# A change to a kernel

A Trainium2 kernel in Tile for eight cores. Each change is traced through the code before it is run; then its result is given, and at the end why.

## The inputs

From the reference program:

~~~python
D_MODEL = 1024
BATCH = 1
SEQ = 256
DEPTH = 2
RG_WIDTH = 512
RG_HEADS = 8
RG_HEAD_DIM = RG_WIDTH // RG_HEADS
RG_CONV = 4
RG_C = 8.0
SB_HEADS = 8
SB_HEAD_DIM = 64
SB_WIDTH = SB_HEADS * SB_HEAD_DIM
SB_QBLOCK = 128
AB_IN = 2 * RG_WIDTH + 3 * SB_WIDTH
AB_MIX = RG_WIDTH + SB_WIDTH
S5_WIDTH = 512
S5_GROUP = 16
S5_GROUPS = S5_WIDTH // S5_GROUP
S5_STATE = 64
MOBA_HEADS = 4
MOBA_HEAD_DIM = 128
MOBA_WIDTH = MOBA_HEADS * MOBA_HEAD_DIM
MOBA_BLOCK = 256
MOBA_TOPK = 3
MOBA_QCHUNK = 32
CD_IN = S5_WIDTH + 3 * MOBA_WIDTH
CD_MIX = S5_WIDTH + MOBA_WIDTH
FFN_HIDDEN = ((8 * D_MODEL + 3 * 256 - 1) // (3 * 256)) * 256
N_EVEN = (DEPTH + 1) // 2
N_ODD = DEPTH // 2
EPS = 1e-6
kernel_name = "hybrid_rglru_stickbreak_s5_moba"
~~~

The reference program's inputs, by name, type and shape, before any split over the cores:

~~~text
x: bfloat16 [1, 256, 1024]
ab_norm: bfloat16 [1, 1024]
ab_w_in: bfloat16 [1, 1024, 2560]
ab_conv_w: bfloat16 [1, 4, 1, 512]
ab_conv_b: bfloat16 [1, 512]
ab_gate_a_w: bfloat16 [1, 8, 64, 64]
ab_gate_a_b: bfloat16 [1, 8, 64]
ab_gate_x_w: bfloat16 [1, 8, 64, 64]
ab_gate_x_b: bfloat16 [1, 8, 64]
ab_lambda: bfloat16 [1, 512]
ab_w_out: bfloat16 [1, 1024, 1024]
cd_norm: bfloat16 [1, 1024]
cd_w_in: bfloat16 [1, 1024, 2048]
cd_lam_re: bfloat16 [1, 32, 64]
cd_lam_im: bfloat16 [1, 32, 64]
cd_log_dt: bfloat16 [1, 32]
cd_b_re: bfloat16 [1, 32, 64, 16]
cd_b_im: bfloat16 [1, 32, 64, 16]
cd_c_re: bfloat16 [1, 32, 16, 64]
cd_c_im: bfloat16 [1, 32, 16, 64]
cd_d: bfloat16 [1, 512]
cd_glu_w: bfloat16 [1, 512, 512]
cd_glu_b: bfloat16 [1, 512]
cd_w_out: bfloat16 [1, 1024, 1024]
ffn_norm: bfloat16 [2, 1024]
ffn_w_gate: bfloat16 [2, 1024, 2816]
ffn_w_up: bfloat16 [2, 1024, 2816]
ffn_w_down: bfloat16 [2, 2816, 1024]
final_norm: bfloat16 [1024]
~~~

## The kernel

This version passes the check below.

~~~python
import contextlib
import math
import numpy as np
from concourse import mybir
import concourse.bass as bass
BF = mybir.dt.bfloat16
FH = mybir.dt.float16
F32 = mybir.dt.float32
ACT = mybir.ActivationFunctionType
OP = mybir.AluOpType
AX = mybir.AxisListType
A = ("core_a", "core_b", "hbm")
EPS = 1e-6
RND = 12582912.0
GC = math.sqrt(2.0 / math.pi)
def input_shard_spec():
    return {
        "ab_conv_w": (None, None, None, A),
        "ab_conv_b": (None, A),
        "ab_gate_a_w": (None, A, None, None),
        "ab_gate_a_b": (None, A, None),
        "ab_gate_x_w": (None, A, None, None),
        "ab_gate_x_b": (None, A, None),
        "ab_lambda": (None, A),
        "ab_w_out": (None, None, A),
        "cd_norm": (None, A),
        "cd_lam_re": (None, A, None),
        "cd_lam_im": (None, A, None),
        "cd_log_dt": (None, A),
        "cd_b_re": (None, A, None, None),
        "cd_b_im": (None, A, None, None),
        "cd_c_re": (None, A, None, None),
        "cd_c_im": (None, A, None, None),
        "cd_d": (None, A),
        "cd_w_out": (None, None, A),
        "ffn_norm": (None, A),
        "ffn_w_gate": (None, None, A),
        "ffn_w_up": (None, None, A),
        "ffn_w_down": (None, None, A),
        "final_norm": (A,),
    }
def kernel(tc, ins, outs):
    nc = tc.nc
    out = outs[0]
    V, S, G, T = nc.vector, nc.scalar, nc.gpsimd, nc.tensor
    with (
        tc.sbuf_pool(name="sb", bufs=1) as pool,
        tc.sbuf_pool(name="scr", bufs=18) as scr,
        tc.psum_pool(name="ps", bufs=7) as pp,
        tc.psum_pool(name="pw", bufs=1) as pwp,
        tc.manual_schedule(engines={mybir.EngineType.PE, mybir.EngineType.Activation, mybir.EngineType.DVE, mybir.EngineType.Pool}),
    ):
        cnt = [0]
        def sb(shape, dt=F32, name=None):
            cnt[0] += 1
            return pool.tile(shape, dt, name=name or f"t{cnt[0]}", tag=f"g{cnt[0]}")
        def sc(shape, dt=F32):
            cnt[0] += 1
            return scr.tile(shape, dt, name=f"s{cnt[0]}", tag="s")
        def ps(dt=F32):
            cnt[0] += 1
            return pp.tile([128, 512 if dt == F32 else 1024], dt, name=f"p{cnt[0]}", tag="ps")
        def act(o, i, f, **kw):
            return S.activation(o, i, f, **kw)
        def stt(o, a, s, b, op0, op1, eng=None, **kw):
            return (eng or V).scalar_tensor_tensor(o, a, s, b, op0, op1, **kw)
        def ts(o, a, s1, s2, op0, op1=None, eng=None):
            if op1 is None:
                return (eng or V).tensor_scalar(o, a, s1, None, op0)
            return (eng or V).tensor_scalar(o, a, s1, s2, op0, op1)
        def tt(o, a, b, op, eng=None):
            return (eng or V).tensor_tensor(o, a, b, op)
        ld = nc.sync.dma_start
        lda = nc.scalar.dma_start
        ldp = nc.gpsimd.dma_start
        xn = sb([128, 2, 1024], BF)
        rows = sb([24, 128], BF)
        abn = sb([8, 128], BF)
        rows64 = sb([16, 128], BF)
        wab = sb([128, 8, 5, 64], BF)
        wax = sb([128, 2, 64], BF)
        ldt4 = sb([1, 4], BF)
        lamr = sb([1, 64], BF)
        xo = sb([128, 2, 128], BF)
        wv = ins["ab_w_in"][0].rearrange("(k p) (s c) -> p k s c", p=128, s=5)
        ld(out=xn[:, 0, :], in_=ins["x"][0, 0:128, :])
        lda(out=abn[:], in_=ins["ab_norm"][0].rearrange("(k p) -> k p", p=128))
        pid = nc.sync.partition_id()
        lda(out=xn[:, 1, :], in_=ins["x"][0, 128:256, :])
        ident = sb([128, 128], BF)
        ones16 = sb([128, 128], BF)
        G.memset(ones16[:], 1.0)
        G.affine_select(ident[:], ones16[:], [[-1, 128]], OP.is_equal, 0.0, base=0, channel_multiplier=1)
        for s in range(5):
            ld(out=wab[:, :, s, :], in_=wv[:, :, s, bass.ds(pid * 64, 64)])
            if s == 1:
                ld(out=lamr[:], in_=ins["ab_lambda"][:, :])
                ld(out=rows64[6:7, 0:64], in_=ins["ab_gate_x_b"][0])
                ld(out=rows64[7:8, 0:64], in_=ins["cd_d"][:, :])
        ld(out=ldt4[:], in_=ins["cd_log_dt"][:, :])
        ldp(out=rows64[0:4, 0:64], in_=ins["ab_conv_w"][0, :, 0, :])
        ldp(out=wax[0:64, 0, :], in_=ins["ab_gate_a_w"][0, 0])
        ldp(out=wax[0:64, 1, :], in_=ins["ab_gate_x_w"][0, 0])
        ldp(out=rows64[4:5, 0:64], in_=ins["ab_conv_b"][:, :])
        ldp(out=rows64[5:6, 0:64], in_=ins["ab_gate_a_b"][0])
        lrow = sb([4, 128], BF)
        ld(out=lrow[0:2, :], in_=ins["cd_lam_re"][0].rearrange("(j g) n -> j (g n)", g=2))
        ld(out=lrow[2:4, :], in_=ins["cd_lam_im"][0].rearrange("(j g) n -> j (g n)", g=2))
        ld(out=xo[:], in_=ins["x"][0].rearrange("(i p) d -> p i d", p=128)[:, :, bass.ds(pid * 128, 128)])
        wo0 = sb([128, 8, 128], BF)
        wov = ins["ab_w_out"][0].rearrange("(h c p) n -> h p c n", h=2, p=64)
        ld(out=wo0[0:64], in_=wov[0])
        ld(out=wo0[64:128], in_=wov[1])
        wg, wu, wd = [], [], []
        for l in range(2):
            wg.append(sb([128, 8, 352], BF)), wu.append(sb([128, 8, 352], BF)), wd.append(sb([128, 8, 3, 128], BF))
        def ldg(l):
            v = ins["ffn_w_gate"][l].rearrange("(k p) c -> p k c", p=128)
            return [(wg[l][:, 4 * h:4 * h + 4], v[:, 4 * h:4 * h + 4]) for h in range(2)]
        def ldu(l):
            v = ins["ffn_w_up"][l].rearrange("(k p) c -> p k c", p=128)
            return [(wu[l][:, 4 * h:4 * h + 4], v[:, 4 * h:4 * h + 4]) for h in range(2)]
        def ldd(l):
            dv = ins["ffn_w_down"][l].rearrange("(c r) n -> c r n", c=8)
            return [
                (wd[l][:, :, 0:2, :], dv[:, 0:256, :].rearrange("c (m t) n -> m c t n", t=2)),
                (wd[l][0:96, :, 2, :], dv[:, 256:352, :].rearrange("c m n -> m c n")),
            ]
        def load(pairs):
            for o, i_ in pairs:
                ld(out=o, in_=i_)
        bre = sb([128, 2, 16], BF)
        bim = sb([128, 2, 16], BF)
        cri = sb([64, 2, 2, 64], BF)
        fgrow = sb([1, 128], BF)
        slopes = nc.inline_tensor(np.array([[-(2.0 ** (-2.0 * (c // 2 + 1)))] for c in range(8)], np.float32), name="nslopes")
        nsl1 = sb([1, 1])
        small = [
            (rows[4:6, :], ins["ffn_norm"][:, :]),
            (rows[6:7, :], ins["cd_norm"][:, :]),
            (rows[0:4, :], ins["cd_glu_b"][0].rearrange("(k p) -> k p", p=128)),
            (nsl1[:], slopes[bass.ds(pid, 1), 0:1]),
            (bre[:], ins["cd_b_re"][0].rearrange("(j g) n q -> (g n) j q", g=2)),
            (bim[:], ins["cd_b_im"][0].rearrange("(j g) n q -> (g n) j q", g=2)),
            (cri[:, 0, 0, :], ins["cd_c_re"][0].rearrange("g p n -> (g p) n")),
            (cri[:, 1, 0, :], ins["cd_c_im"][0].rearrange("g p n -> (g p) n")),
            (fgrow[:], ins["final_norm"][:].unsqueeze(0)),
        ]
        big = [*ldg(0), *ldu(0)]
        for n in range(4):
            ld(out=big[n][0], in_=big[n][1])
            for o, i_ in small[3 * n:3 * n + 3]:
                ld(out=o, in_=i_)
        wcd = sb([128, 8, 448], BF)
        cv = ins["cd_w_in"][0].rearrange("(k p) c -> p k c", p=128)
        def ldc(s):
            ld(out=wcd[:, :, 64 + 128 * s:192 + 128 * s], in_=cv[:, :, bass.ds(512 * (s + 1) + (pid // 2) * 128, 128)])
        glw = sb([128, 4, 512], BF)
        wo1 = sb([128, 8, 128], BF)
        def after(dst, src):
            G.tensor_copy(dst, src)
        onesb = sb([128, 512], BF)
        V.memset(onesb[:], 1.0)
        wps = pwp.tile([128, 512], F32, name="wps", tag="wps")
        def warm(n):
            for _ in range(n):
                T.matmul(wps[:], lhsT=onesb[:, 0:128], rhs=onesb[:], start=True, stop=True)
        warm(5)
        wrm = sb([1, 1])
        epsc = sb([128, 1])
        V.memset(epsc[:], EPS)
        mhalf = sb([128, 2])
        V.memset(mhalf[:], -0.5)
        spm = sb([1, 64])
        act(wrm[:], ident[0:1, 0:1], ACT.Softplus)
        ones32 = sb([128, 128])
        V.memset(ones32[:], 1.0)
        onesbig = sb([128, 384])
        V.memset(onesbig[:], 1.0)
        pbuf = sb([128, 385])
        V.memset(pbuf[:, 0:1], 1.0)
        w = sb([128, 384], FH)
        V.memset(w[:, 127:128], 0.0)
        V.memset(w[:, 383:384], 0.0)
        xrp = sb([128, 260], FH)
        V.memset(xrp[:, 0:4], 0.0)
        ident32 = sb([128, 128])
        V.tensor_copy(ident32[:], ident[:])
        ident16 = sb([128, 128], FH)
        V.tensor_copy(ident16[:], ident[:])
        vp = nc.vector.partition_id()
        id2 = sb([128, 64])
        ld4 = sb([1, 4])
        tt(id2[:], ident32[:, 0:64], ident32[:, 64:128], OP.add)
        def rstd_of(dst, msq):
            G.tensor_tensor(dst, msq, mhalf[:], OP.pow)
        def bcast(rs, eng=None):
            pr = ps()
            for i in range(2):
                T.matmul(pr[:, 128 * i:128 * i + 128], lhsT=rs[:, i:i + 1].broadcast_to([128, 128]), rhs=ident16[:], start=True, stop=True)
            rb = sb([128, 256])
            if eng is None:
                act(rb[:], pr[:, 0:256], ACT.Copy)
            else:
                V.tensor_copy(rb[:], pr[:, 0:256])
            return rb
        ssq0 = sb([128, 2])
        ssqb = sb([128, 1])
        junk = sb([128, 1024], BF)
        junk2 = sb([128, 1024], BF)
        pgab = ps(BF)
        T.transpose(pgab[:, 0:8], abn[:], ident[0:8, 0:8])
        warm(2)
        gab = sb([128, 8])
        V.tensor_copy(gab[:], pgab[:, 0:8])
        wc = sb([128, 4, 192], FH)
        cwc = sb([128, 4])
        pcw = ps(BF)
        hT = sb([128, 8, 256], FH)
        act(junk[:], xn[:, 0, :], ACT.Square, scale=1.0 / 32.0, accum_out=ssq0[:, 0:1])
        act(junk2[:, 512:1024], xn[:, 1, 512:1024], ACT.Square, scale=1.0 / 32.0, accum_out=ssqb[:])
        stt(junk2[:, 0:512], xn[:, 1, 0:512], 1.0 / 1024.0, xn[:, 1, 0:512], OP.mult, OP.mult, accum_out=ssq0[:, 1:2])
        r0 = sb([128, 2], FH)
        for k in range(8):
            pt = ps(BF)
            for i in range(2):
                T.transpose(pt[:, i * 128:i * 128 + 128], xn[:, i, 128 * k:128 * k + 128], ident[:])
            if k == 2:
                warm(1)
            if k == 5:
                T.transpose(pcw[:, 0:4], rows64[0:4, :], ident[0:4, 0:4])
            if k % 2:
                ts(hT[:, k, :], pt[:, 0:256], gab[:, k:k + 1], None, OP.mult)
            else:
                act(hT[:, k, :], pt[:, 0:256], ACT.Copy, scale=gab[:, k:k + 1])
            if k == 0:
                ts(ssq0[:], ssq0[:], EPS, None, OP.add)
                tt(ssq0[:, 1:2], ssq0[:, 1:2], ssqb[:], OP.add)
                rstd_of(r0[:], ssq0[:])
            if k == 1:
                V.tensor_copy(rows64[0:4, 64:128], rows64[0:4, 0:64])
            if k == 3:
                V.tensor_copy(wax[64:128, :, :], wax[0:64, :, :])
            if k == 5:
                V.tensor_copy(cwc[:], pcw[:, 0:4])
        act(spm[:], lamr[:], ACT.Softplus, scale=-1.0)
        for t_ in range(4):
            act(wc[:, t_, 0:64], id2[:], ACT.Copy, scale=cwc[:, t_:t_ + 1])
        act(wrm[:], ones32[0:1, 0:1], ACT.Exp)
        for t_ in range(4):
            ts(wc[:, t_, 64:192], wax[:].rearrange("p a b -> p (a b)"), cwc[:, t_:t_ + 1], None, OP.mult, eng=V if t_ < 2 else G)
        G.tensor_copy(ld4[:], ldt4[:])
        y0 = [sb([128, 8, 128], FH) for _ in range(2)]
        xs = [[sb([128, 8, 128], d) for _ in range(2)] for d in (FH, FH, BF)]
        sq = [sb([128, 8, 2]) for _ in range(4)]
        hal = [[sb([128, 8, 256], d) for _ in range(2)] for d in (FH, BF)]
        hlast = [[sb([128, 8, 128], d) for _ in range(2)] for d in (FH, BF)]
        y5 = sb([128, 8, 256], BF)
        ym = sb([128, 8, 128], BF)
        fin = [sb([128, 8, 128], BF) for _ in range(2)]
        allb = [*y0, *xs[0], *xs[1], *xs[2], *sq, *hal[0], *hal[1], *hlast[0], *hlast[1], y5, ym, *fin]
        hv = [slice(0, 128), slice(128, 256)]
        cc_cm = tc.collective(replica_groups=[list(range(8))], shared_outs=[b[:] for b in allb], sems=len(allb))
        es = contextlib.ExitStack()
        cc = es.enter_context(cc_cm)
        m01 = sb([128, 384])
        G.affine_select(m01[:, 0:128], onesbig[:, 0:128], [[-1, 128]], OP.is_ge, 0.0, base=127, channel_multiplier=-1)
        G.affine_select(m01[:, 128:384], onesbig[:, 128:384], [[-1, 256]], OP.is_ge, 0.0, base=127, channel_multiplier=-1)
        iot = sb([128, 69])
        G.iota(iot[:, 0:5], [[1, 5]], base=0, channel_multiplier=0, allow_small_or_imprecise_dtypes=True)
        G.iota(iot[:, 5:69], [[4, 64]], base=0, channel_multiplier=0, allow_small_or_imprecise_dtypes=True)
        dist = sb([128, 384])
        G.iota(dist[:], [[-1, 384]], base=128, channel_multiplier=1, allow_small_or_imprecise_dtypes=True)
        G.affine_select(dist[:], dist[:], [[-1, 384]], OP.is_ge, 1.0e30, base=128, channel_multiplier=1)
        wbz = sb([128, 2, 2, 4, 32], BF)
        cwz = sb([128, 3, 2, 4, 32], BF)
        c0z = sb([128, 2, 2, 32], BF)
        tpl = sb([128, 2, 4, 32], BF)
        pxg = ps()
        rb0 = None
        for k in range(8):
            if k == 4:
                rb0 = bcast(r0, V)
                p64 = sb([64, 8])
                pt = ps(BF)
                T.transpose(pt[0:64, 0:8], rows64[0:8, 0:64], ident[0:8, 0:8])
                V.tensor_copy(p64[:], pt[0:64, 0:8])
                cb16 = sb([64, 1], BF)
                V.tensor_copy(cb16[:], p64[0:64, 4:5])
            wk = wab[:, k, 0:2, :].rearrange("p a b -> p (a b)")
            T.matmul(pxg[:, 0:256], lhsT=wk, rhs=hT[:, k, :], start=k == 0, stop=k==7)
        pqk = ps()
        for k in range(8):
            wk = wab[:, k, 2:4, :].rearrange("p a b -> p (a b)")
            T.matmul(pqk[:, 0:256], lhsT=wk, rhs=hT[:, k, :], start=k == 0, stop=k == 7)
        pb = ps()
        T.matmul(pb[0:64, 0:1], lhsT=wax[0:64, 0, :], rhs=cb16[:], start=True, stop=True)
        T.matmul(pb[64:128, 0:1], lhsT=wax[0:64, 1, :], rhs=cb16[:], start=True, stop=True)
        T.matmul(pb[0:64, 2:3], lhsT=spm[:], rhs=ones32[0:1, 0:1], start=True, stop=True)
        tt(xrp[0:64, 4:260], pxg[0:64, 0:256], rb0[0:64], OP.mult)
        xrf = sc([64, 256])
        tt(xrf[:], pxg[0:64, 0:256], rb0[0:64], OP.mult)
        tt(xrp[64:128, 4:260], xrf[:], xrp[0:64, 4:260], OP.subtract)
        qT = sb([64, 256], FH)
        kT = sb([64, 256], FH)
        tt(kT[:][:, ::-1], pqk[64:128, 0:256], rb0[64:128], OP.mult)
        act(qT[:], pqk[0:64, 0:256], ACT.Copy)
        rib = sb([128, 1])
        sp4 = sb([64, 1])
        nsp4 = sb([64, 1])
        tt(rib[0:64], pb[0:64, 0:1], p64[0:64, 5:6], OP.add)
        tt(rib[64:128], pb[64:128, 0:1], p64[0:64, 6:7], OP.add)
        ts(rib[:], rib[:], 0.5, None, OP.mult)
        ts(sp4[:], pb[0:64, 2:3], 4.0, None, OP.mult)
        ts(nsp4[:], pb[0:64, 2:3], -4.0, None, OP.mult)
        pc1 = ps()
        pc2 = ps()
        for t_ in range(4):
            T.matmul(pc1[:, 0:256], lhsT=wc[:, t_, 64:192], rhs=xrp[:, 1 + t_:257 + t_], start=t_ == 0, stop=t_ == 3)
        gt = sc([64, 256])
        tt(gt[:], pxg[64:128, 0:256], rb0[64:128], OP.mult)
        r2 = sb([128, 2])
        ts(r2[:], r0[:], 1.0 / 16.0, None, OP.mult)
        g2 = sc([64, 256])
        stt(g2[:], gt[:], 0.044715, gt[:], OP.mult, OP.mult)
        stt(g2[:], g2[:], 1.0, gt[:], OP.add, OP.mult)
        rcol = sb([128, 2])
        V.tensor_copy(rcol[:], r0[:])
        pc = sb([128, 24])
        gcd, lre, lim = pc[:, 6:7], pc[:, 15:17], pc[:, 17:19]
        glb = pc[:, 0:4]
        gf = [pc[:, 4:5], pc[:, 5:6]]
        pz = ps()
        T.matmul(pz[:, 0:128], lhsT=qT[:, 0:128], rhs=kT[:, 128:256], start=True, stop=True)
        T.matmul(pz[:, 128:384], lhsT=qT[:, 128:256], rhs=kT[:, :], start=True, stop=True)
        for t_ in range(4):
            T.matmul(pc2[0:64, 0:256], lhsT=wc[:, t_, 0:64], rhs=xrp[:, 1 + t_:257 + t_], start=t_ == 0, stop=t_ == 3)
        pcv = ps(BF)
        T.transpose(pcv[:, 0:4], lrow[:], ident[0:4, 0:4])
        pl4 = ps()
        T.matmul(pl4[:, 0:4], lhsT=ones32[0:1, :], rhs=ld4[:], start=True, stop=True)
        pv = ps()
        for i in range(2):
            for k in range(8):
                T.matmul(pv[:, i * 64:i * 64 + 64], lhsT=hT[:, k, i * 128:i * 128 + 128], rhs=wab[:, k, 4, :], start=k == 0, stop=k == 7)
        warm(6)
        with es:
            sem_i = iter(cc.sems)
            def gather(dst, src):
                s = next(sem_i)
                inc = cc.remote_dma_broadcast_einops(dst, src, remote_sem=s, repeat="R p f -> S p R f")
                cc.wait_inc(s, inc, acquire=[dst])
            tri = sc([128, 256])
            act(tri[:], pc1[:, 0:256], ACT.Tanh, scale=0.5, bias=rib[:])
            thr, thi = tri[0:64], tri[64:128]
            thz = sc([128, 384])
            for b0, b1, i in ((0, 128, 0), (128, 384, 1)):
                act(thz[:, b0:b1], pz[:, b0:b1], ACT.Tanh, scale=r2[:, i:i + 1])
            ldt = sb([128, 2])
            plv = pl4[:, 0:4].rearrange("p (j g) -> p g j", g=2)
            V.tensor_copy(ldt[0:64, :], plv[0:64, 0, :])
            V.tensor_copy(ldt[64:128, :], plv[64:128, 1, :])
            V.tensor_copy(pc[:, 15:19], pcv[:, 0:4])
            av = sc([64, 256])
            act(av[:], thr, ACT.Exp, scale=nsp4[:], bias=nsp4[:])
            dt_ = sb([128, 2])
            act(dt_[:], ldt[:], ACT.Exp)
            tau = sc([64, 256])
            act(tau[:], thr, ACT.Tanh, scale=sp4[:], bias=sp4[:])
            keep = sc([128, 384])
            ts(keep[:], thz[:], -0.5, 0.5, OP.mult, OP.add)
            xcb = sc([128, 256])
            ts(xcb[64:128], pc2[0:64, 0:256], p64[:, 4:5], None, OP.add)
            th = sc([64, 256])
            act(th[:], g2[:], ACT.Tanh, scale=GC)
            lrk = sb([128, 2])
            phi = sb([128, 2])
            tmp = sb([128, 2])
            tt(lrk[:], lre, dt_[:], OP.mult, eng=G)
            tt(phi[:], lim, dt_[:], OP.mult, eng=G)
            ts(phi[:], phi[:], 1.0 / (2 * math.pi), None, OP.mult, eng=G)
            a2 = sc([64, 256])
            tt(a2[:], av[:], av[:], OP.mult, eng=G)
            V.tensor_tensor_scan(pbuf[:, 1:385], keep[:], m01[:], 1.0, OP.mult, OP.max)
            vv = sc([64, 256])
            stt(vv[:], a2[:], 1.0, tau[:], OP.add, OP.mult)
            sq_t = sc([64, 256])
            magk = sb([128, 2, 5])
            act(magk[:, :, 1], lrk[:], ACT.Exp)
            act(wrm[:], ones32[0:1, 0:1], ACT.Sqrt)
            act(sq_t[:], vv[:], ACT.Sqrt)
            m1 = sc([64, 256])
            for v in hv:
                tt(th[:, v], th[:, v], gt[:, v], OP.mult, eng=G)
                tt(th[:, v], th[:, v], gt[:, v], OP.add, eng=G)
            tt(w[:, 0:127][:, ::-1], pbuf[:, 1:128], pbuf[:, 2:129], OP.subtract)
            tt(w[:, 128:383][:, ::-1], pbuf[:, 129:384], pbuf[:, 130:385], OP.subtract)
            pw = ps(FH)
            for i in range(3):
                T.transpose(pw[:, 128 * i:128 * i + 128], w[:, 128 * i:128 * i + 128], ident16[:])
            bv = sc([64, 256])
            wT = sc([128, 384], FH)
            vr = sb([128, 128], FH)
            hs = sc([64, 256])
            pay0 = [sb([128, 128], FH) for _ in range(2)]
            py = [ps() for _ in range(2)]
            stt(m1[:], thi, 1.0, xcb[64:128], OP.add, OP.mult)
            tt(bv[:], m1[:], sq_t[:], OP.mult)
            for i in range(2):
                act(vr[:, 64 * i:64 * i + 64], pv[:, 64 * i:64 * i + 64], ACT.Copy, scale=rcol[:, i:i + 1])
            act(wT[:, 0:128], pw[:, 0:128], ACT.Copy)
            act(wT[:, 128:384], pw[:, 128:384], ACT.Copy)
            T.matmul(py[0][64:128, 0:128], lhsT=vr[:, 0:64], rhs=wT[:, 0:128], start=True, stop=True)
            T.matmul(py[1][64:128, 0:128], lhsT=vr[:, 0:64], rhs=wT[:, 128:256], start=True, stop=False)
            T.matmul(py[1][64:128, 0:128], lhsT=vr[:, 64:128], rhs=wT[:, 256:384], start=False, stop=True)
            for h in range(2):
                V.tensor_tensor_scan(hs[:, hv[h]], av[:, hv[h]], bv[:, hv[h]], hs[:, 127:128] if h else 0.0, OP.mult, OP.add)
                act(pay0[h][64:128, :], py[h][64:128, 0:128], ACT.Copy)
                stt(pay0[h][0:64, :], hs[:, hv[h]], 0.25, th[:, hv[h]], OP.mult, OP.mult)
                gather(y0[h][:], pay0[h][:])
            after(wcd[0:1, 0, 0:1], pay0[1][0:1, 0:1])
            ld(out=wcd[:, :, 0:64], in_=cv[:, :, bass.ds(pid * 64, 64)])
            ts(tmp[:], phi[:], RND, RND, OP.add, OP.subtract)
            tt(phi[:], phi[:], tmp[:], OP.subtract)
            for t_ in (c0z, wbz, cwz, tpl):
                G.memset(t_[:], 0.0)
            G.memset(magk[:, :, 0], 1.0)
            tt(magk[:, :, 2], magk[:, :, 1], magk[:, :, 1], OP.mult, eng=G)
            tt(magk[:, :, 3], magk[:, :, 2], magk[:, :, 1], OP.mult, eng=G)
            tt(magk[:, :, 4], magk[:, :, 2], magk[:, :, 2], OP.mult, eng=G)
            trig = sb([128, 2, 2, 69])
            magT = sb([128, 2, 2, 64])
            wbT = sb([128, 4, 128], BF)
            D = sb([128, 256])
            hglb = sb([128, 4])
            gfin = sb([128, 128])
            def bc(ap, n, ax):
                a = ap.unsqueeze(ax)
                sh = list(a.shape)
                sh[ax] = n
                return a.broadcast_to(sh)
            def s5_constants():
                a4 = sb([128, 2, 2, 69])
                rn = sb([128, 2, 2, 69])
                for j in range(2):
                    ts(a4[:, 0, j, :], iot[:], phi[:, j:j + 1], None, OP.mult)
                ts(a4[:, 1], a4[:, 0], 0.25, None, OP.add)
                ts(rn[:], a4[:], RND, RND, OP.add, OP.subtract)
                yield
                sl = [(slice(64 * g, 64 * g + 64), slice(16 * g, 16 * g + 16)) for g in range(2)]
                c2 = sb([128, 2, 2, 16])
                pv_ = pcri[:, 0:128].rearrange("p (r j g q) -> p r j g q", r=2, j=2, g=2)
                for s_, q_ in sl:
                    g = s_.start // 64
                    V.tensor_copy(c2[s_, 0], pv_[s_, 0, :, g, :])
                    ts(c2[s_, 1], pv_[s_, 1, :, g, :], -1.0, None, OP.mult)
                for s_, q_ in sl:
                    V.tensor_copy(c0z[s_, :, :, q_], c2[s_])
                yield
                tt(a4[:], a4[:], rn[:], OP.subtract)
                act(trig[:], a4[:], ACT.Sin, scale=2 * math.pi)
                sh = sb([128, 2])
                act(sh[:], phi[:], ACT.Sin, scale=math.pi)
                t4 = sb([128, 4])
                t2 = sb([128, 2])
                den = sb([128, 2])
                A_ = sb([128, 2, 2, 5])
                nn = sb([128, 4])
                F_ = sb([128, 2, 2])
                t5 = sb([128, 4])
                mag1 = magk[:, :, 1]
                yield
                tt(t4[:], pc[:, 15:19], pc[:, 15:19], OP.mult)
                tt(A_[:, 0], magk[:], trig[:, 1, :, 0:5], OP.mult)
                tt(sh[:], sh[:], sh[:], OP.mult)
                tt(A_[:, 1], magk[:], trig[:, 0, :, 0:5], OP.mult)
                stt(sh[:], sh[:], -2.0, mag1, OP.mult, OP.mult)
                tt(den[:], t4[:, 0:2], t4[:, 2:4], OP.add)
                V.tensor_copy(nn[:, 2:4], A_[:, 1, :, 1])
                stt(nn[:, 0:2], mag1, -1.0, sh[:], OP.add, OP.add)
                yield
                V.reciprocal(den[:], den[:])
                tt(t4[:], nn[:], pc[:, 15:19], OP.mult)
                tt(t5[:, 0:2], nn[:, 2:4], lre, OP.mult)
                tt(t5[:, 2:4], nn[:, 0:2], lim, OP.mult)
                tt(t2[:], t4[:, 0:2], t4[:, 2:4], OP.add)
                tt(t4[:, 0:2], t5[:, 0:2], t5[:, 2:4], OP.subtract)
                tt(F_[:, 0], t2[:], den[:], OP.mult)
                tt(F_[:, 1], t4[:, 0:2], den[:], OP.mult)
                def prods(src, lo, rev, eng):
                    pr = [sc([128, 2, 4, 16]) for _ in range(4)]
                    for ai in range(2):
                        ap = A_[:, ai, :, lo:lo + 4]
                        if rev:
                            ap = ap[:, :, ::-1]
                        for si in range(2):
                            tt(pr[2 * ai + si][:], bc(ap, 16, 3), bc(src[:, si], 4, 2), OP.mult, eng=eng)
                    return pr
                yield
                bb = sb([128, 2, 2, 16])
                m_ = sb([128, 2, 2, 16])
                n_ = sb([128, 2, 2, 16])
                for ri in range(2):
                    fb = bc(F_[:, ri], 16, 2)
                    tt(m_[:, ri], bre[:], fb, OP.mult)
                    tt(n_[:, ri], bim[:], fb, OP.mult)
                yield
                tt(bb[:, 0], m_[:, 0], n_[:, 1], OP.subtract)
                tt(bb[:, 1], n_[:, 0], m_[:, 1], OP.add)
                pb_ = prods(bb, 0, True, G)
                yield
                pc_ = prods(c2, 1, False, V)
                yield
                for s_, q_ in sl[:1]:
                    tt(wbz[s_, 0, :, :, q_], pb_[0][s_], pb_[3][s_], OP.subtract)
                    tt(wbz[s_, 1, :, :, q_], pb_[1][s_], pb_[2][s_], OP.add)
                yield
                act(wrm[:], ones32[0:1, 0:1], ACT.Exp)
                for s_, q_ in sl[1:]:
                    tt(wbz[s_, 0, :, :, q_], pb_[0][s_], pb_[3][s_], OP.subtract)
                    tt(wbz[s_, 1, :, :, q_], pb_[1][s_], pb_[2][s_], OP.add)
                for j in range(2):
                    ts(magT[:, :, j, :], onesbig[:, 0:128].rearrange("p (a b) -> p a b", a=2), magk[:, j, 4:5], None, OP.mult)
                V.memset(magT[:, :, :, 0:1], 0.0)
                ts(hglb[:], glb, 0.5, None, OP.mult)
                yield
                pt = ps(BF)
                for ri in range(2):
                    for j in range(2):
                        o_ = (ri * 2 + j) * 128
                        T.transpose(pt[:, o_:o_ + 128], wbz[:, ri, j].rearrange("p a b -> p (a b)"), ident[:])
                kp = ps()
                for j in range(2):
                    for ri in range(2):
                        T.matmul(kp[:, 32 * j:32 * j + 32], lhsT=wbz[:, ri, j].rearrange("p a b -> p (a b)"), rhs=c0z[:, ri, j, :], start=ri == 0, stop=ri == 1)
                act(wbT[:].rearrange("p a b -> p (a b)"), pt[:, 0:512], ACT.Copy)
                kv = kp[:, 0:64].rearrange("p (j q) -> p j q", j=2)
                dg_ = sb([32, 2, 32])
                for j in range(2):
                    ts(dg_[:, j, :], ident32[32 * j:32 * j + 32, 32 * j:32 * j + 32], p64[32 * j:32 * j + 32, 7:8], None, OP.mult)
                dk = sb([32, 2, 32])
                tt(dk[:], kv[96:128], dg_[:], OP.add)
                for s_, q_ in sl:
                    tt(cwz[s_, 0, :, :, q_], pc_[0][s_], pc_[3][s_], OP.add, eng=G)
                    tt(cwz[s_, 1, :, :, q_], pc_[2][s_], pc_[1][s_], OP.subtract, eng=G)
                yield
                for io in range(4):
                    act(tpl[32 * io:32 * io + 32, :, io, :], dk[:], ACT.Copy)
                    for jo in range(io):
                        lag = io - jo
                        act(tpl[32 * jo:32 * jo + 32, :, io, :], kv[32 * (3 - lag):32 * (3 - lag) + 32], ACT.Copy)
                yield
                for s_, q_ in sl:
                    tt(cwz[s_, 2, :, :, q_], pc_[1][s_], pc_[2][s_], OP.subtract)
                yield
            gen = s5_constants()
            def fill(n):
                for _ in range(n):
                    next(gen, None)
            xr_ = sb([128, 256])
            V.tensor_copy(cri[:, :, 1, :], cri[:, :, 0, :])
            pt = ps(BF)
            for i in range(2):
                T.transpose(pt[:, 128 * i:128 * i + 128], xo[:, i, :], ident[:])
            act(xr_[:], pt[:, 0:256], ACT.Copy)
            pt = ps(BF)
            T.transpose(pt[:, 0:7], rows[0:7, :], ident[0:7, 0:7])
            pl = ps()
            T.matmul(pl[:, 0:128], lhsT=ones16[0:1, :], rhs=fgrow[:], start=True, stop=True)
            T.matmul(pl[:, 128:129], lhsT=ones32[0:1, :], rhs=nsl1[:], start=True, stop=True)
            warm(2)
            pcri = ps(BF)
            for ri in range(2):
                T.transpose(pcri[:, 64 * ri:64 * ri + 64], cri[:, ri].rearrange("p a b -> p (a b)"), ident[0:64, 0:64])
            V.tensor_copy(pc[:, 0:7], pt[:, 0:7])
            act(wrm[:], ones32[0:1, 0:1], ACT.Silu)
            xg = sb([128, 256])
            ts(xg[:], xr_[:], gf[0], None, OP.mult)
            nsl = sb([128, 1])
            act(gfin[:], pl[:, 0:128], ACT.Copy)
            act(nsl[:], pl[:, 128:129], ACT.Copy)
            fill(1)
            def rstd_cols(sqall):
                tot = sb([128, 2])
                V.tensor_reduce(tot[:], sqall[:].rearrange("p c i -> p i c"), AX.X, OP.add)
                rs = sb([128, 2], FH)
                rstd_of(rs[:], tot[:])
                return rs
            def publish(dst, sqd, p_, gcol, xgprev, xprev, hold, early=0, mid=0, wn=1, xtra=None, late=0):
                xn_ = sb([128, 256])
                xq = sc([128, 256], BF)
                for h, v in enumerate(hv):
                    pay = sc([128, 128], dst[h].dtype)
                    stt(pay[:], p_[h][:, 0:128], gcol, xgprev[:, v], OP.mult, OP.add)
                    gather(dst[h][:], pay[:])
                    tt(xn_[:, v], p_[h][:, 0:128], xprev[:, v], OP.add)
                    act(xq[:, v], xn_[:, v], ACT.Square)
                    if h == 0:
                        fill(early)
                if not late:
                    for o in hold:
                        after(o, xq[0:1, 128:129])
                warm(wn)
                fill(mid)
                if xtra:
                    xtra(xn_)
                def sums():
                    pq = ps()
                    for i in range(2):
                        T.matmul(pq[:, i:i + 1], lhsT=xq[:, hv[i]], rhs=onesb[:, 0:1], start=True, stop=True)
                    sqp = sb([128, 2])
                    ts(sqp[:], pq[:, 0:2], 1.0 / 1024.0, EPS / 8.0, OP.mult, OP.add)
                    gather(sqd[:], sqp[:])
                    if late:
                        for o in hold:
                            after(o, sqp[0:1, 0:1])
                return xn_, sums
            def scaled(x_, g_):
                o = sb([128, 256])
                ts(o[:], x_[:], g_, None, OP.mult)
                return o
            def ffn_up(l, idle):
                xa, sqa = xs[l * 2], sq[l * 2]
                rb = None
                def proj(p, w_, M, csl, h, c0, ks=range(8)):
                    for k in ks:
                        T.matmul(p[0:M, c0:c0 + 128], lhsT=w_[:, k, csl], rhs=xa[h][:, k, :], start=k == 0, stop=k == 7)
                def gated(dst, pg, pu, M, n, v, then=None):
                    gs, si, ur = sc([128, n]), sc([128, n], FH), sc([128, n], FH)
                    hp = sc([128, n], dst.dtype)
                    tt(gs[0:M], pg[0:M, 0:n], rb[0:M, v], OP.mult)
                    act(si[0:M], gs[0:M], ACT.Silu)
                    if then:
                        then()
                    tt(ur[0:M], pu[0:M, 0:n], rb[0:M, v], OP.mult)
                    tt(hp[0:M], ur[0:M], si[0:M], OP.mult)
                    gather(dst[0:M], hp[0:M])
                for t_ in range(2):
                    csl = slice(t_, 256, 2)
                    pg, pu = ps(), ps()
                    if t_ == 0:
                        proj(pg, wg[l], 128, csl, 0, 0)
                        proj(pu, wu[l], 128, csl, 0, 0)
                        rs = rstd_cols(sqa)
                        idle(-1)
                        proj(pg, wg[l], 128, csl, 1, 128)
                        proj(pu, wu[l], 128, csl, 1, 128, range(0, 4))
                        rb = bcast(rs)
                        proj(pu, wu[l], 128, csl, 1, 128, range(4, 8))
                    else:
                        for h in range(2):
                            proj(pg, wg[l], 128, csl, h, 128 * h)
                        for h in range(2):
                            proj(pu, wu[l], 128, csl, h, 128 * h)
                    gated(hal[l][t_], pg, pu, 128, 256, slice(0, 256), (lambda: idle(0)) if t_ else None)
                    if t_:
                        idle(t_)
                for h in range(2):
                    pg, pu = ps(), ps()
                    proj(pg, wg[l], 96, slice(256, 352), h, 0)
                    proj(pu, wu[l], 96, slice(256, 352), h, 0)
                    gated(hlast[l][h], pg, pu, 96, 128, hv[h])
                idle(2)
            po = [ps() for _ in range(2)]
            for h in range(2):
                for c in range(8):
                    T.matmul(po[h][:, 0:128], lhsT=wo0[:, c, :], rhs=y0[h][:, c, :], start=c == 0, stop=c == 7)
            x1, sums = publish(xs[0], sq[0], po, gf[0], xg, xr_, [wd[0][0:1, 0, n, 0:1] for n in (0, 2)], mid=1, wn=2, late=1)
            sums()
            fill(1)
            load(ldd(0))
            def idle0(t_):
                if t_ < 2:
                    fill(2 if t_ < 0 else 1)
            down = ((0, 0), (0, 1), (1, 0), (2, 0), (1, 1), (2, 1))
            x1g = sb([128, 256])
            ffn_up(0, idle0)
            ts(x1g[:], x1[:], gcd, None, OP.mult)
            fill(1)
            pd = [ps() for _ in range(2)]
            for t_, h in down:
                for c in range(8):
                    if t_ < 2:
                        T.matmul(pd[h][:, 0:128], lhsT=wd[0][:, c, t_, :], rhs=hal[0][t_][:, c, hv[h]], start=t_ == 0 and c == 0, stop=False)
                    else:
                        T.matmul(pd[h][:, 0:128], lhsT=wd[0][0:96, c, 2, :], rhs=hlast[0][h][0:96, c, :], start=False, stop=c == 7)
            hold = [t[0:1, 0, 0:1] for t in (wcd[:, :, 64:], wcd[:, :, 192:], wcd[:, :, 320:], glw, wo1)]
            x2, sums2 = publish(xs[1], sq[1], pd, gcd, x1g, x1, hold, 0, 1, 2)
            sums2()
            fill(1)
            warm(2)
            for s in range(3):
                ldc(s)
            ld(out=glw[:], in_=ins["cd_glu_w"][0].rearrange("(k p) c -> p k c", p=128))
            ld(out=wo1[:], in_=ins["cd_w_out"][0].rearrange("(k p) n -> p k n", p=128))
            xa = xs[1]
            pu5 = ps()
            for h in range(2):
                for j in range(2):
                    for o_ in range(4):
                        c0 = 64 * j + 32 * h
                        for k in range(8):
                            T.matmul(pu5[32 * o_:32 * o_ + 32, c0:c0 + 32], lhsT=wcd[:, k, 32 * j:32 * j + 32], rhs=xa[h][:, k, :].rearrange("p (c i) -> p i c", i=4)[:, o_, :], start=k == 0, stop=k == 7)
            rs = rstd_cols(sq[1])
            pus = sb([128, 2, 64])
            act(pus[:].rearrange("p j c -> p (j c)"), pu5[:, 0:128], ACT.Copy)
            fill(1)
            pr1 = ps()
            for o_ in range(4):
                for i in range(2):
                    T.matmul(pr1[32 * o_:32 * o_ + 32, 32 * i:32 + 32 * i], lhsT=rs[:, i:i + 1].broadcast_to([128, 32]), rhs=ident16[:].rearrange("p (c i) -> p i c", i=4)[:, o_, :], start=True, stop=True)
            rb = sb([128, 256])
            rs32 = sb([128, 2])
            ub = sb([128, 2, 64], BF)
            pr = ps()
            for i in range(2):
                T.matmul(pr[:, 128 * i:128 * i + 128], lhsT=rs[:, i:i + 1].broadcast_to([128, 128]), rhs=ident16[:], start=True, stop=True)
            fill(1)
            act(rb[:], pr[:, 0:256], ACT.Copy)
            tt(ub[:], pus[:], bc(pr1[:, 0:64], 2, 1), OP.mult)
            V.tensor_copy(rs32[:], rs[:])
            pbu = ps()
            pq = ps()
            warm(1)
            for ri in range(2):
                for j in range(2):
                    T.matmul(pbu[:, 128 * ri + 64 * j:128 * ri + 64 * j + 64], lhsT=wbT[:, 2 * ri + j, :], rhs=ub[:, j, :], start=True, stop=True)
            pk = ps()
            for h in range(2):
                for k in range(8):
                    T.matmul(pq[:, hv[h]], lhsT=wcd[:, k, 64:192], rhs=xa[h][:, k, :], start=k == 0, stop=k == 7)
            for h in range(2):
                for k in range(8):
                    T.matmul(pk[:, hv[h]], lhsT=wcd[:, k, 192:320], rhs=xa[h][:, k, :], start=k == 0, stop=k == 7)
            p5 = ps()
            psc = ps()
            qT1 = sb([128, 128], FH)
            kT1 = sb([128, 256], FH)
            qs = ((vp % 2) * 128)
            cosb = bc(trig[:, 1, :, 5:69], 2, 1)
            sinb = bc(trig[:, 0, :, 5:69], 2, 1)
            bx = sb([128, 2, 2, 64])
            by = sb([128, 2, 2, 64])
            zin = sb([128, 2, 2, 64])
            zs = sb([128, 2, 2, 64])
            pbv = pbu[:, 0:256].rearrange("p (r j c) -> p r j c", r=2, j=2)
            fill(1)
            tt(bx[:], pbv, cosb, OP.mult)
            tt(by[:], pbv, sinb, OP.mult)
            tt(zin[:, 0], bx[:, 0], by[:, 1], OP.add)
            tt(zin[:, 1], by[:, 0], bx[:, 1], OP.subtract)
            kr = sc([128, 256])
            act(kr[:], pk[:, 0:256], ACT.Copy)
            tt(kT1[:], kr[:], rb[:], OP.mult, eng=G)
            fl = "p a b c -> p (a b c)"
            V.tensor_tensor_scan(zs[:].rearrange(fl), magT[:].rearrange(fl), zin[:].rearrange(fl), 0.0, OP.mult, OP.add)
            dx = sb([128, 2, 2, 64], BF)
            dy = sb([128, 2, 2, 64], BF)
            tt(dx[:], zs[:], cosb, OP.mult)
            tt(dy[:], zs[:], sinb, OP.mult)
            tt(qT1[:], pq[:, bass.ds(qs, 128)], rb[:, bass.ds(qs, 128)], OP.mult)
            ts(D[:], dist[:, bass.ds(((vp + 1) % 2) * 128, 256)], nsl[:], None, OP.mult)
            for j in range(2):
                o_ = p5[:, 64 * j:64 * j + 64]
                T.matmul(o_, lhsT=tpl[:, j].rearrange("p a b -> p (a b)"), rhs=ub[:, j, :], start=True, stop=False)
                for d_, ri, v_ in ((dx, 0, 0), (dx, 1, 1), (dy, 0, 2), (dy, 1, 0)):
                    T.matmul(o_[:, 1:64], lhsT=cwz[:, v_, j].rearrange("p a b -> p (a b)"), rhs=d_[:, ri, j, 0:63], start=False, stop=d_ is dy and ri == 1)
            T.matmul(psc[:, 0:256], lhsT=qT1[:], rhs=kT1[:], start=True, stop=True)
            y2 = sb([128, 128])
            ys = sb([128, 128])
            act(ys[:], p5[:, 0:128], ACT.Square, scale=math.sqrt(0.044715))
            stt(y2[:], ys[:], 1.0, p5[:, 0:128], OP.add, OP.mult)
            yt = sb([128, 128])
            act(yt[:], y2[:], ACT.Tanh, scale=GC)
            yh = sb([128, 128])
            ts(yh[:], p5[:, 0:128], 0.25, None, OP.mult)
            yf = sb([128, 128], BF)
            stt(yf[:], yt[:], 1.0, yh[:], OP.add, OP.mult)
            pay5 = sb([64, 256], BF)
            for n in range(8):
                o_, j = n // 2, n % 2
                dst = pay5[32 * j:32 * j + 32, :].rearrange("p (c i) -> p i c", i=4)[:, o_, :]
                src = yf[32 * o_:32 * o_ + 32, 64 * j:64 * j + 64]
                if n < 5:
                    V.tensor_copy(dst, src)
                else:
                    act(dst, src, ACT.Copy)
            gather(y5[0:64], pay5[:])
            for k in (0, 4):
                after(wg[1][0:1, k, 0:1], pay5[0:1, 0:1])
            load(ldg(1))
            lg = sc([128, 256])
            stt(lg[:], psc[:, 0:256], 128.0 ** -0.5, D[:], OP.mult, OP.add)
            mx = sb([128, 1])
            V.tensor_reduce(mx[:], lg[:], AX.X, OP.max, negate=True)
            v1 = sb([128, 256], BF)
            pe = sc([128, 256], BF)
            sm = sb([128, 1])
            act(pe[:], lg[:], ACT.Exp, bias=mx[:], accum_out=sm[:])
            V.reciprocal(sm[:], sm[:])
            dg = sb([128, 128], BF)
            ts(dg[:], ident[:], sm[:], None, OP.mult)
            pv = ps()
            for i in range(2):
                for k in range(8):
                    T.matmul(pv[:, 128 * i:128 * i + 128], lhsT=xa[i][:, k, :], rhs=wcd[:, k, 320:448], start=k == 0, stop=k == 7)
            warm(6)
            act(v1[:, 0:128], pv[:, 0:128], ACT.Copy, scale=rs32[:, 0:1])
            act(v1[:, 128:256], pv[:, 128:256], ACT.Copy, scale=rs32[:, 1:2])
            yo = y5[0:64].rearrange("p (m e) f -> p m e f", e=2)[:, :, 1, :]
            yu = y5[64:128].rearrange("p (m e) f -> p m e f", e=2)[:, :, 0, :]
            V.tensor_copy(yu[:, 0:2], yo[:, 0:2])
            V.tensor_copy(yu[:, 2:4], yo[:, 2:4])
            pw = ps()
            for i in range(2):
                T.matmul(pw[:, 128 * i:128 * i + 128], lhsT=pe[:, 128 * i:128 * i + 128], rhs=dg[:], start=True, stop=True)
            pT = sc([128, 256], BF)
            act(pT[:], pw[:, 0:256], ACT.Copy)
            yg = sb([128, 4, 256], BF)
            po = [ps() for _ in range(2)]
            for m in range(4):
                for v in hv if m == 3 else [slice(0, 256)]:
                    p_ = ps()
                    for k in range(4):
                        T.matmul(p_[:, v], lhsT=glw[:, k, 128 * m:128 * m + 128], rhs=y5[:, 2 * k, v], start=k == 0, stop=k == 3)
                    if m == 0:
                        py = ps()
                        for i in range(2):
                            T.matmul(py[:, 0:128], lhsT=v1[:, 128 * i:128 * i + 128], rhs=pT[:, 128 * i:128 * i + 128], start=i == 0, stop=i == 1)
                        paym = sc([128, 128], BF)
                        V.tensor_copy(paym[:], py[:, 0:128])
                        gather(ym[:], paym[:])
                        for k in (0, 4):
                            after(wu[1][0:1, k, 0:1], paym[0:1, 0:1])
                        load(ldu(1))
                        x2g = scaled(x2, gf[1])
                    th_ = sc([128, 256], BF)
                    act(th_[:, v], p_[:, v], ACT.Tanh, bias=hglb[:, m:m + 1])
                    stt(yg[:, m, v], th_[:, v], 1.0, y5[:, 2 * m, v], OP.add, OP.mult)
            for h, v in enumerate(hv):
                for k in range(2):
                    T.matmul(po[h][:, 0:128], lhsT=wo1[:, k, :], rhs=yg[:, k, v], start=k == 0, stop=False)
                for k in range(4):
                    T.matmul(po[h][:, 0:128], lhsT=wo1[:, 4 + k, :], rhs=ym[:, 2 * k + h, :], start=False, stop=False)
            for k in range(2, 4):
                for h, v in enumerate(hv):
                    T.matmul(po[h][:, 0:128], lhsT=wo1[:, k, :], rhs=yg[:, k, v], start=False, stop=k == 3)
            hold = [wd[1][0:1, 0, n, 0:1] for n in (0, 2)]
            x3n = sb([128, 256])
            prn = ps()
            def turn(x_):
                for i in range(2):
                    T.transpose(prn[:, 128 * i:128 * i + 128], x_[:, 128 * i:128 * i + 128], ident32[:])
            _, sums = publish(xs[2], sq[2], po, gf[1], x2g, x2, hold, xtra=turn, wn=3)
            sums()
            warm(1)
            act(wrm[:], ones32[0:1, 0:1], ACT.Silu)
            act(x3n[:], prn[:, 0:256], ACT.Copy)
            load(ldd(1))
            def idle1(t_):
                pass
            ffn_up(1, idle1)
            pdl = [ps() for _ in range(2)]
            for t_, i in down:
                for c in range(8):
                    if t_ < 2:
                        T.matmul(pdl[i][:, 0:128], lhsT=hal[1][t_][:, c, hv[i]], rhs=wd[1][:, c, t_, :], start=t_ == 0 and c == 0, stop=False)
                    else:
                        T.matmul(pdl[i][:, 0:128], lhsT=hlast[1][i][0:96, c, :], rhs=wd[1][0:96, c, 2, :], start=False, stop=c == 7)
            payf = sc([128, 256], BF)
            x4 = sc([128, 256])
            act(wrm[:], ones32[0:1, 0:1], ACT.Sqrt)
            sqf = sb([128, 2])
            jk = sc([128, 256])
            for i in range(2):
                s_ = slice(128 * i, 128 * i + 128)
                tt(x4[:, s_], pdl[i][:, 0:128], x3n[:, s_], OP.add)
                tt(payf[:, s_], x4[:, s_], gfin[:], OP.mult)
                if i == 0:
                    gather(fin[0][:], payf[:, s_])
                act(jk[:, s_], x4[:, s_], ACT.Square, accum_out=sqf[:, i:i + 1])
            gather(sq[3][:], sqf[:])
            gather(fin[1][:], payf[:, 128:256])
            rf = sb([128, 2])
            V.tensor_reduce(rf[:], sq[3][:].rearrange("p c i -> p i c"), AX.X, OP.add)
            act(rf[:], rf[:], ACT.Sqrt, scale=1.0 / 1024.0, bias=epsc[:])
            V.reciprocal(rf[:], rf[:])
            of = sb([128, 2, 8, 128], BF)
            for i, c0, q in ((0, 0, nc.sync), (0, 4, nc.scalar), (1, 0, nc.sync), (1, 4, nc.scalar)):
                o, f = of[:, i, c0:c0 + 4], fin[i][:, c0:c0 + 4]
                ts(o, f, rf[:, i:i + 1], None, OP.mult)
                q.dma_start(out=out[0, 128 * i:128 * i + 128, 128 * c0:128 * c0 + 512], in_=o.rearrange("p c d -> p (c d)"))
~~~

## The check

Each version is built for the chip and then run in the instruction-level simulator with its race detector on. The run must end, and the outputs must be finite and agree with the reference within bounds. A version can fail by a data race, a semaphore race, a deadlock, NaN or inf, wrong values, a read of memory that it has not written, or a refusal by the build. The simulator fills memory that was never written with NaN and refuses most reads of bytes that still belong to an earlier tile. Tile gives a tile its slot at its first write; tiles of one tag take their slots in the order in which the code first writes them, while other ready work may be reordered; a deadlock over slots is found when the kernel is built.

## Change 1, to the kernel above

~~~diff
--- before.py
+++ after.py
@@ -370,7 +370,7 @@
             keep = sc([128, 384])
             ts(keep[:], thz[:], -0.5, 0.5, OP.mult, OP.add)
             xcb = sc([128, 256])
-            ts(xcb[64:128], pc2[0:64, 0:256], p64[:, 4:5], None, OP.add)
+            ts(xcb[64:128], pc2[0:64, 0:256], p64[:, 4:5], None, OP.add, eng=G)
             th = sc([64, 256])
             act(th[:], g2[:], ACT.Tanh, scale=GC)
             lrk = sb([128, 2])
@@ -380,7 +380,7 @@
             tt(phi[:], lim, dt_[:], OP.mult, eng=G)
             ts(phi[:], phi[:], 1.0 / (2 * math.pi), None, OP.mult, eng=G)
             a2 = sc([64, 256])
-            tt(a2[:], av[:], av[:], OP.mult, eng=G)
+            tt(a2[:], av[:], av[:], OP.mult)
             V.tensor_tensor_scan(pbuf[:, 1:385], keep[:], m01[:], 1.0, OP.mult, OP.max)
             vv = sc([64, 256])
             stt(vv[:], a2[:], 1.0, tau[:], OP.add, OP.mult)
@@ -390,6 +390,9 @@
             act(wrm[:], ones32[0:1, 0:1], ACT.Sqrt)
             act(sq_t[:], vv[:], ACT.Sqrt)
             m1 = sc([64, 256])
+            vr = sb([128, 128], FH)
+            for i in range(2):
+                ts(vr[:, 64 * i:64 * i + 64], pv[:, 64 * i:64 * i + 64], rcol[:, i:i + 1], None, OP.mult, eng=G)
             for v in hv:
                 tt(th[:, v], th[:, v], gt[:, v], OP.mult, eng=G)
                 tt(th[:, v], th[:, v], gt[:, v], OP.add, eng=G)
@@ -400,14 +403,11 @@
                 T.transpose(pw[:, 128 * i:128 * i + 128], w[:, 128 * i:128 * i + 128], ident16[:])
             bv = sc([64, 256])
             wT = sc([128, 384], FH)
-            vr = sb([128, 128], FH)
             hs = sc([64, 256])
             pay0 = [sb([128, 128], FH) for _ in range(2)]
             py = [ps() for _ in range(2)]
             stt(m1[:], thi, 1.0, xcb[64:128], OP.add, OP.mult)
             tt(bv[:], m1[:], sq_t[:], OP.mult)
-            for i in range(2):
-                act(vr[:, 64 * i:64 * i + 64], pv[:, 64 * i:64 * i + 64], ACT.Copy, scale=rcol[:, i:i + 1])
             act(wT[:, 0:128], pw[:, 0:128], ACT.Copy)
             act(wT[:, 128:384], pw[:, 128:384], ACT.Copy)
             T.matmul(py[0][64:128, 0:128], lhsT=vr[:, 0:64], rhs=wT[:, 0:128], start=True, stop=True)
~~~

### Trace

1. The diff, hunk by hunk.
   - Hunk 1: the add that writes `xcb[64:128]` from `pc2[0:64, 0:256]` plus the per-partition scalar `p64[:, 4:5]` gets `eng=G`. It touches the PSUM tile `pc2` (tag "ps") and the scratch tile `xcb` (tag "s").
   - Hunk 2: `tt(a2[:], av[:], av[:], OP.mult, eng=G)` loses `eng=G` and goes to the default, `V`. SBUF only.
   - Hunk 3: `vr = sb([128, 128], FH)` moves up, and two `ts(..., eng=G)` calls fill it from `pv[:, 64 * i:64 * i + 64]` scaled by `rcol[:, i:i + 1]`. It touches the PSUM tile `pv`.
   - Hunk 4: the old `vr` allocation and its two `act(vr..., ACT.Copy, scale=rcol...)` calls go.

2. Hunk 1, operands. `ts` is `(eng or V).tensor_scalar(o, a, s1, None, op0)` when `op1` is None; here the positional arguments are `p64[:, 4:5], None, OP.add`, so `op1` is None and the call becomes `G.tensor_scalar(xcb[64:128], pc2[0:64, 0:256], p64[:, 4:5], None, OP.add)`. `G` is `nc.gpsimd`.
   Where does `pc2` live? `pc2 = ps()`, and `ps` is `pp.tile(...)` with `pp` from `tc.psum_pool(name="ps", bufs=7)`. Its writer is `T.matmul(pc2[0:64, 0:256], lhsT=wc[:, t_, 0:64], ...)`, which can write nothing but PSUM. The input operand is therefore a PSUM access pattern on GpSimd.
   The Trainium skill's PSUM page says GpSimd can neither read nor write PSUM, and that any GpSimd operation with a PSUM operand fails the compiler back end's verifier. Could something reroute it? The call is on `nc.gpsimd` explicitly, not on `nc.any`, so no engine pick stands between the line and the instruction. This hunk is illegal as written.

3. Hunk 1, lanes. The input starts at partition 0 and the output at 64, which is a shift across partitions. On the Vector engine the same shapes ran. On GpSimd the skill gives core k partitions 16k to 16k+15, so the shift raises a further question; the Trainium skill does not say how an elementwise instruction treats it. It need not be decided, since step 2 already stops the instruction.

4. Hunk 2. `a2` is [64, 256] F32 in scratch, `av` the same. `av` is written by `act(av[:], thr, ACT.Exp, ...)` earlier in the code. The reader is `stt(vv[:], a2[:], 1.0, tau[:], OP.add, OP.mult)`, on V behind the multiply, and Tile tracks the dependency on `av` and `a2`. In place of a GpSimd instruction, the Vector queue now holds the `xcb`-free sequence `keep`, `a2`, the scan of `pbuf`, `vv`. `a2` waits for `av` on ScalarE, whose stream has `av` before `dt_`, `tau` and `th`, none of which waits on `a2`. No cycle forms. Scratch first-write order is unchanged: `a2` still follows `th` and precedes `vv`. This hunk closes.

5. Hunk 3, operands. The calls become `G.tensor_scalar(vr[:, 0:64], pv[:, 0:64], rcol[:, 0:1], None, OP.mult)` and the same with columns 64 to 127 and `rcol[:, 1:2]`. The name `pv` at this point is `pv = ps()` before `warm(6)`, filled by `T.matmul(pv[:, i * 64:i * 64 + 64], lhsT=hT[...], rhs=wab[:, k, 4, :], ...)`; the later `pv = ps()` of the attention part comes after. So both new instructions again read PSUM on GpSimd. Same rule, two more violations.

6. Hunk 3, the rest. `vr` is FH in SBUF, its scalar `rcol` is F32, written by `V.tensor_copy(rcol[:], r0[:])` well before. `sb` takes a tag of its own from `cnt`, so moving the allocation renumbers tags and adds no bytes. The readers, `lhsT=vr[:, 0:64]` and `lhsT=vr[:, 64:128]`, come after the writes. Apart from the engine, data and order would hold.

7. Hunk 4. The removed ScalarE copies were the only old writers of `vr`, and hunk 3 supplies the replacement under the same name; no explicit wait went with them. Nothing is left unwritten.

8. Weighing. Are other GpSimd uses in the code also on PSUM, which would cast doubt on the rule's reach? `rstd_of` takes `msq` from SBUF tiles; `tt(kT1[:], kr[:], rb[:], OP.mult, eng=G)` first has `act(kr[:], pk[:, 0:256], ACT.Copy)` bring the PSUM data to SBUF; `after` is given SBUF payloads. The printed GpSimd calls examined keep off PSUM. The three new instructions break the rule on every schedule, before anything runs: the first met is the `xcb` line, then the two `vr` lines. The expected result is a refusal when the kernel is built, for a GpSimd instruction with a PSUM operand.

Verdict before the run: the build refuses it (chance of passing: 2 in 100).

### Result

The version was refused by the build.

~~~text
ValueError: I-437 (InstTensorScalarPtr): ins[0], tensor 'p107_370', is in PSUM, which the Pool engine (nc.gpsimd) cannot read or write, and the compiler refuses it. Issue this instruction on nc.vector or nc.scalar, or give it a tensor in SBUF
~~~

## Trying a fix

Step 2 found this fault: the counter in `ps` makes `p107` the tile `pc2`, `ins[0]` of the `xcb` add on Pool. Step 5's two `vr` lines read `pv` likewise. All three need an engine that reads PSUM; `nc.vector` keeps the `vr` work off ScalarE.

~~~diff
--- before.py
+++ after.py
@@ -371,5 +371,5 @@
             ts(keep[:], thz[:], -0.5, 0.5, OP.mult, OP.add)
             xcb = sc([128, 256])
-            ts(xcb[64:128], pc2[0:64, 0:256], p64[:, 4:5], None, OP.add, eng=G)
+            ts(xcb[64:128], pc2[0:64, 0:256], p64[:, 4:5], None, OP.add)
             th = sc([64, 256])
             act(th[:], g2[:], ACT.Tanh, scale=GC)
@@ -393,5 +393,5 @@
             vr = sb([128, 128], FH)
             for i in range(2):
-                ts(vr[:, 64 * i:64 * i + 64], pv[:, 64 * i:64 * i + 64], rcol[:, i:i + 1], None, OP.mult, eng=G)
+                ts(vr[:, 64 * i:64 * i + 64], pv[:, 64 * i:64 * i + 64], rcol[:, i:i + 1], None, OP.mult)
             for v in hv:
                 tt(th[:, v], th[:, v], gt[:, v], OP.mult, eng=G)
~~~

No Pool instruction of the change then names a PSUM tile. `vr` stands on Vector after `rcol` and before its matmuls, and the work that `pv` needs stands earlier in the code, so the fixed engine orders form no cycle. The first-write order of the "s" and "ps" tags is that of the passing kernel. The product and its FH output stay the same. The remaining risk is a small one, an unforeseen ordering effect of `a2` and `vr` on Vector. Chance of passing: 95 in 100.

The patched version passed the check.

The run confirms that the lines pass once Pool names no PSUM tile; the patched version was not run on a chip. The patch cures the fault and adds no wait for its own sake. It gives up all three moves to GpSimd: `xcb` is back on Vector, and `vr` lands there too. `a2` on Vector and the earlier `vr` passed together, so neither is proven alone.

## Why change 1 failed

The deciding rule stands in the message and in the Trainium skill's PSUM page: GpSimd can neither read nor write PSUM, and an instruction with such an operand is refused. The build stopped before reporting the two `vr` calls.

In the passing kernel `xcb` ran on `V` and `vr` on ScalarE through `act`, both able to read PSUM. Moving `a2` to `V` concerns SBUF only and plays no part in the refusal.

On a chip. The build refuses this version, so no program exists and nothing reaches a chip.

The trace in hindsight. The forecast was right, and step 2 decided it. Step 5's finding on the two `vr` calls holds by the same rule, though the message stopped before them; the patched version issues them on `V`.

Step 3 left open how the shift from partition 0 to 64 behaves on GpSimd. No run settles it: the build stopped first, and the patched version makes that shift on Vector. Step 4's finding on `a2` agrees with the patched version, which keeps `a2` on `V` and passed, but it was not run by itself.

To carry over. When a change moves an instruction to GpSimd with `eng=G`, trace each tensor operand to the pool that made it; one from a PSUM pool is refused by the build, whatever the order and timing.
